# A change to a kernel

A Trainium2 kernel in Tile for eight cores. Each change is traced through the code before it is run; then its result is given, and at the end why.

## The inputs

From the reference program:

~~~python
D_MODEL = 1024
BATCH = 1
SEQ = 1024
DEPTH = 2
N_A_LAYERS = DEPTH // 2
N_B_LAYERS = DEPTH - N_A_LAYERS
MLSTM_HEADS = 8
MLSTM_QK_DIM = D_MODEL // 2 // MLSTM_HEADS
MLSTM_V_DIM = D_MODEL // MLSTM_HEADS
MLSTM_CHUNK = 64
MLSTM_SPLITS = [MLSTM_HEADS * MLSTM_QK_DIM, MLSTM_HEADS * MLSTM_QK_DIM, MLSTM_HEADS * MLSTM_V_DIM,
                MLSTM_HEADS * MLSTM_V_DIM, MLSTM_HEADS, MLSTM_HEADS]
MLSTM_IN = sum(MLSTM_SPLITS)
FOX_HEADS = 16
FOX_HEAD_DIM = D_MODEL // FOX_HEADS
FOX_BLOCK = 128
D_FF = 2816
CONV_WIDTH = 3
EPS = 1e-6
kernel_name = 'hybrid_mlstm_fox_yoco_trunk'
_drawn_inputs = setup_float32
def setup_float32(seed: int = 0) -> dict:
    key = jax.random.key(0)
    ks = jax.random.split(key, 24)
    D, H = D_MODEL, MLSTM_HEADS
    f32 = jnp.float32
    def nrm(k, shape, scale):
        return jax.random.normal(k, shape, f32) * scale
    def gain(k, shape):
        return 1.0 + 0.05 * jax.random.normal(k, shape, f32)
    x = jax.random.normal(ks[0], (BATCH, SEQ, D), f32)
    norm_mix_pre = gain(ks[1], (DEPTH, D))
    norm_mix_post = gain(ks[2], (DEPTH, D))
    norm_ffn_pre = gain(ks[3], (DEPTH, D))
    norm_ffn_post = gain(ks[4], (DEPTH, D))
    mlstm_w_in = nrm(ks[5], (N_A_LAYERS, D, MLSTM_IN), D ** -0.5)
    mlstm_b_gate = jnp.concatenate([
        nrm(ks[6], (N_A_LAYERS, H), 0.1),
        jax.random.uniform(ks[7], (N_A_LAYERS, H), f32, minval=3.0, maxval=6.0)], axis=-1)
    mlstm_norm = gain(ks[8], (N_A_LAYERS, H * MLSTM_V_DIM))
    mlstm_w_out = nrm(ks[9], (N_A_LAYERS, H * MLSTM_V_DIM, D), (H * MLSTM_V_DIM) ** -0.5)
    kv_norm = gain(ks[10], (D,))
    kv_w = nrm(ks[11], (D, 2 * D + FOX_HEADS), D ** -0.5)
    kv_b_f = jax.random.uniform(ks[12], (FOX_HEADS,), f32, minval=1.0, maxval=6.0)
    fox_w_qg = nrm(ks[13], (N_B_LAYERS, D, 2 * D), D ** -0.5)
    fox_w_out = nrm(ks[14], (N_B_LAYERS, D, D), D ** -0.5)
    ffn_w_up = nrm(ks[15], (DEPTH, D, 2 * D_FF), D ** -0.5)
    ffn_conv_w = nrm(ks[16], (DEPTH, CONV_WIDTH, 2 * D_FF), CONV_WIDTH ** -0.5)
    ffn_conv_b = nrm(ks[17], (DEPTH, 2 * D_FF), 0.02)
    ffn_w_down = nrm(ks[18], (DEPTH, D_FF, D), D_FF ** -0.5)
    return {'x': x, 'norm_mix_pre': norm_mix_pre, 'norm_mix_post': norm_mix_post,
            'norm_ffn_pre': norm_ffn_pre, 'norm_ffn_post': norm_ffn_post,
            'mlstm_w_in': mlstm_w_in, 'mlstm_b_gate': mlstm_b_gate, 'mlstm_norm': mlstm_norm,
            'mlstm_w_out': mlstm_w_out, 'kv_norm': kv_norm, 'kv_w': kv_w, 'kv_b_f': kv_b_f,
            'fox_w_qg': fox_w_qg, 'fox_w_out': fox_w_out, 'ffn_w_up': ffn_w_up,
            'ffn_conv_w': ffn_conv_w, 'ffn_conv_b': ffn_conv_b, 'ffn_w_down': ffn_w_down}
def setup_float32(seed=0):
    import zlib
    import numpy as np
    out = dict(_drawn_inputs(seed))
    spreads = {}
    factors = {}
    for name, (base, spread) in spreads.items():
        noise = np.random.default_rng([zlib.crc32(name.encode()), seed]).standard_normal(out[name].shape)
        drawn = base * np.exp(spread * noise) if base else spread * noise
        out[name] = __import__('jax').numpy.asarray(drawn.astype(out[name].dtype))
    for name, factor in factors.items():
        out[name] = (out[name] * factor).astype(out[name].dtype)
    return out
def setup_inputs():
    return {k: jnp.asarray(v).astype(jnp.bfloat16) for k, v in setup_float32(0).items()}
~~~

## The kernel

This version passes the check below. Parts that the changes do not touch are left out, as marked.

~~~python
from contextlib import ExitStack
from concourse import bass, mybir
F32 = mybir.dt.float32
BF = mybir.dt.bfloat16
ACT = mybir.ActivationFunctionType
ALU = mybir.AluOpType
AX = mybir.AxisListType
G8 = [list(range(8))]
EPS = 1e-6
D = 1024
NEG = -1.0e30
SEGS = ((0, 512), (512, 384), (896, 128))
# ... lines 13 to 16 left out
def kernel(tc, ins, outs):
    nc = tc.nc
    pid = nc.partition_id()
    V, A, P, T, Y = nc.vector, nc.scalar, nc.gpsimd, nc.tensor, nc.sync
    sync_dep = mybir.DependencyInfo(mybir.DependencyClass.Sync, mybir.DependencyReason.DATA)
    with ExitStack() as es:
        cst = es.enter_context(tc.sbuf_pool(name="cst", bufs=1))
        wts = es.enter_context(tc.sbuf_pool(name="wts", bufs=1))
        reg = es.enter_context(tc.sbuf_pool(name="reg", bufs=1))
        rg2 = es.enter_context(tc.sbuf_pool(name="rg2", bufs=1))
        act = es.enter_context(tc.sbuf_pool(name="act", bufs=1))
# ... lines 28 to 37 stand in the diff
            return reg.tile(shape, dt, name=name, tag=name, offset=off)
        def r2tile(shape, dt, name, off):
            return rg2.tile(shape, dt, name=name, tag=name, offset=off)
        def after(inst, *deps):
            for d in deps:
                if d is not None:
                    tc.add_manual_dep(inst.ins, d.ins.name, sync_dep, reason="dma_gate")
            return inst
        A.preload_act_table_set("natural_log_exp_and_others")
        x_sb = cst.tile([128, D], BF, name="x_sb")
        Y.dma_start(out=x_sb[:], in_=ins["x"][0])
        nrow = cst.tile([40, 128], BF, name="nrow")
        A.dma_start(out=nrow[0:16, :], in_=ins["norm_mix_pre"].rearrange("l (k p) -> (l k) p", p=128))
# ... lines 51 to 59 left out
        bgb = cst.tile([128, 16], BF, name="bgb")
        Y.dma_start(out=bgb[:], in_=ins["mlstm_b_gate"][0:1, :].partition_broadcast(128))
        mnw = cst.tile([128, 128], BF, name="mnw")
        Y.dma_start(out=mnw[:], in_=ins["mlstm_norm"][0:1, :].partition_broadcast(128))
        ones = cst.tile([128, 128], F32, name="ones")
        V.memset(ones[:], 1.0)
        idf = cst.tile([128, 128], F32, name="idf")
        P.affine_select(idf[:], ones[:], pattern=[[-1, 128]], compare_op=ALU.is_equal, fill=0.0, base=0, channel_multiplier=1)
        idb = cst.tile([128, 128], BF, name="idb")
        V.tensor_copy(idb[:], idf[:])
        mhalf = cst.tile([128, 8], F32, name="mhalf")
        V.memset(mhalf[:], -0.5)
        def rstd(src, name):
            r = sml.tile([128, src.shape[-1]], F32, name=name)
            P.tensor_tensor(r[:], src, mhalf[:, 0 : src.shape[-1]], ALU.pow)
            return r
        def diag(r, name, r2=None):
            d = tmp.tile([128, 128], BF, name=name, tag=name)
            if r2 is None:
                V.tensor_scalar(d[:], idb[:], r, None, ALU.mult)
            else:
                V.tensor_scalar(d[:], idb[:], r, r2, ALU.mult, ALU.mult)
            return d
        def junk():
            return tmp.tile([128, 1024], BF, name="jk", tag="jk", bufs=1)
        def warm(n):
            w = tp_tile([128, 512], F32, "warm")
            for _ in range(n):
                T.matmul(w[:], idb[:], x_sb[:, 0:512], start=True, stop=True)
        def stats(proj, wb, name, xres=None):
            st = sml.tile([128, 3, 4], F32, name="st")
            V.memset(st[:, :, 3:4], 0.0)
            V.memset(st[:, 0, 3:4], EPS)
            yw = act.tile([128, D], BF, name=name + "yw", tag="yw")
            for q, (c, n) in enumerate(SEGS):
                sl = slice(c, c + n)
                y = proj(q)
                ys = tmp.tile([128, 512], BF, name="ys", tag="ys", bufs=1)
                A.copy(ys[:, 0:n], y)
                j = junk()
                A.activation(j[:, 0:n], y, ACT.Square, scale=1.0 / 32, accum_out=st[:, 0, q : q + 1])
                V.tensor_tensor(yw[:, sl], ys[:, 0:n], wb[:, sl], ALU.mult)
# ... lines 102 to 108 stand in the diff
                    V.tensor_tensor_reduce(j[:, 0:n], yw[:, sl], yw[:, sl], 1.0 / D, 0.0, ALU.mult, ALU.add, st[:, 1, q : q + 1])
                V.tensor_tensor_reduce(j[:, 0:n], yw[:, sl], xres[:, sl], 2.0 / D, 0.0, ALU.mult, ALU.add, st[:, 2, q : q + 1])
            sm = sml.tile([128, 3], F32, name="sm")
            k = 3 if xres is not None else 1
            V.tensor_reduce(sm[:, 0:k], st[:, 0:k, :], AX.X, ALU.add)
            return yw, sm
        def turned(xb, dB, yw=None, dA=None):
            hps = [tp_tile([128, 4, 128], F32, "hps") for _ in range(2)]
            for kt in range(8):
                sl = slice(kt * 128, kt * 128 + 128)
                o = hps[kt // 4][:, kt % 4, :]
                T.matmul(o, xb[:, sl], dB[:], start=True, stop=yw is None)
# ... lines 121 to 131 stand in the diff
            s1 = sml.tile([128, 1], F32, name="s1")
            V.scalar_tensor_tensor(s1[:], u[:], r[:], s0, ALU.mult, ALU.add)
            t1 = sml.tile([128, 1], F32, name="t1")
            V.tensor_scalar(t1[:], s1[:], 0.0, EPS, ALU.max, ALU.add)
            r2 = rstd(t1[:], "r2")
            dB = diag(r2[:], "dB")
            dA = diag(r[:], "dA", r2[:])
            return r, yw, s1, turned(xb, dB, yw, dA)
        def update(r, yw, xres, name):
            x1 = xres if name != "a" else act.tile([128, D], F32, name=name + "x", tag="xr")
            x1b = act.tile([128, D], BF, name=name + "xb", tag="xb")
            V.scalar_tensor_tensor(x1[:], yw[:], r[:], xres[:], ALU.mult, ALU.add)
            A.copy(x1b[:], x1[:])
            return x1, x1b
        def gather(hps, wcol):
            halls = [rtile([128, 8, 256], BF, f"hall{p}", p * 4096) for p in range(4)]
            srcs = [r2tile([128, 256], BF, f"hs{p}", 512 * p) for p in range(4)]
            if wcol is None:
                for p in range(2):
                    A.copy(srcs[p][:], hps[0][:, 2 * p : 2 * p + 2, :])
                    V.tensor_copy(srcs[2 + p][:], hps[1][:, 2 * p : 2 * p + 2, :])
            else:
                for p in range(2):
                    for q in range(2):
                        kt = 2 * p + q
                        A.activation(
                            srcs[p][:, q * 128 : q * 128 + 128], hps[0][:, kt, :], ACT.Copy, scale=ncol[:, wcol + kt : wcol + kt + 1]
                        )
                    V.tensor_tensor(
                        srcs[2 + p][:].rearrange("p (k t) -> p k t", k=2),
                        hps[1][:, 2 * p : 2 * p + 2, :],
                        ncol[:, wcol + 4 + 2 * p : wcol + 6 + 2 * p].unsqueeze(2).broadcast_to([128, 2, 128]),
# ... lines 164 to 174 left out
        def hrhs(halls, kt, hf):
            o = (kt % 2) * 128
            return halls[kt // 2][:, 4 * hf : 4 * hf + 4, o : o + 128]
        def hlhs(halls, kt, r):
            o = (kt % 2) * 128
            return halls[kt // 2][:, r, o : o + 128]
# ... lines 181 to 184 left out
        def out_proj(mixA, wo, then=None):
            def seg(q):
                c, n = SEGS[q]
                y = mm_tile("yo")
                for r in range(8):
                    m = T.matmul(y[:, 0:n], mixA[:, r, :], wo[:, r, c : c + n], start=r == 0, stop=r == 7)
                if q == 0 and then:
                    then(m)
                return y[:, 0:n]
            return seg
# ... lines 195 to 223 left out
        PAIRS = {0: ((0, 1), (2, 3)), 1: ((0, 1), (2, 3), (4, 5), (6, 7))}
        def piece(i, hf):
            t0 = max(128 * i, 512 * hf)
# ... lines 227 to 235 left out
        s0 = cst.tile([128, 1], F32, name="s0")
# ... lines 237 to 243 left out
        hps = turned(x_sb, dB)
        H = gather(hps, 0)
# ... lines 246 to 252 left out
        mkrb = cst.tile([128, 128], BF, name="mkrb")
# ... lines 254 to 262 left out
        vps = [mm_tile("vps0"), mm_tile("vps1")]
        qk = mm_tile("qkps")
        first_mm = None
        for kt in range(8):
            for r in range(8):
                c0 = (r % 4) * 256
                m = T.matmul(vps[r // 4][:, c0 : c0 + 130], hlhs(H, kt, r), win[:, kt, 256:386], start=kt == 0 and c0 % 512 == 0, stop=kt == 7 and c0 % 512 > 0)
                first_mm = first_mm or m
            for hf in range(2):
                T.matmul(qk[:, hf * 512 : hf * 512 + 512], win[:, kt, 0:128], hrhs(H, kt, hf), start=kt == 0, stop=kt == 7)
        after(Y.dma_start(out=win[:, :, 128:256], in_=w_in[:, :, bass.ds(pid * 128 + 2048, 128)]), first_mm)
        wo = [wts.tile([128, 8, D], BF, name="wo0", tag="wo")]
# ... lines 275 to 278 left out
        def load_up(l, c, *dep):
            w = wts.tile([128, 8, 512], BF, name=f"wup{l}_{c}", tag=f"wup{c}")
            src = ins["ffn_w_up"][l].rearrange("(k p) c -> p k c", p=128)
            for gv in range(2):
                c0 = gv * 2816 + c * 256
                after(Y.dma_start(out=w[:, :, gv * 256 : gv * 256 + 256], in_=src[:, :, c0 : c0 + 256]), *dep)
            return w
        def load_down(l, c, *dep):
            w = rtile([128, 2, D], BF, f"wdn{l}_{c}", c * 4096)
            src = ins["ffn_w_down"][l].rearrange("(f p) d -> p f d", p=128)
            after(Y.dma_start(out=w[:], in_=src[:, 2 * c : 2 * c + 2, :]), *dep)
            return w
        wpost = []
        def load_wpost(nm, l, *dep):
            t = cst.tile([128, D], BF, name=f"{nm}{l}", tag="wpost", bufs=2)
            after(Y.dma_start(out=t[:], in_=ins[nm][l : l + 1, :].partition_broadcast(128)), *dep)
            wpost.append(t)
# ... lines 296 to 302 stand in the diff
        bfx = cst.tile([128, 2], BF, name="bfx")
        Y.dma_start(out=bfx[:], in_=ins["kv_b_f"].rearrange("(o c) -> o c", o=1)[:, bass.ds(pid * 2, 2)].partition_broadcast(128))
        load_wpost("norm_ffn_post", 0)
        wup[0] += [load_up(0, 1)]
        wkq = wts.tile([128, 8, 514], BF, name="wkq", tag="wqk")
        kvw = ins["kv_w"].rearrange("(k p) c -> p k c", p=128)
        qgw = ins["fox_w_qg"][0].rearrange("(k p) c -> p k c", p=128)
        Y.dma_start(out=wkq[:, :, 0:128], in_=kvw[:, :, bass.ds(pid * 128, 128)])
        Y.dma_start(out=wkq[:, :, 128:256], in_=kvw[:, :, bass.ds(pid * 128 + 1024, 128)])
        Y.dma_start(out=wkq[:, :, 256:258], in_=kvw[:, :, bass.ds(pid * 2 + 2048, 2)])
        Y.dma_start(out=wkq[:, :, 258:386], in_=qgw[:, :, bass.ds(pid * 128 + 1024, 128)])
        Y.dma_start(out=wkq[:, :, 386:514], in_=qgw[:, :, bass.ds(pid * 128, 128)])
        wup[0] += [load_up(0, c) for c in range(2, 4)]
        mnh = cst.tile([128, 128], F32, name="mnh")
        sgw = r2tile([128, 8, 128], BF, "sgw", 6208)
        def o_proj(ops, rs):
            for r in rs:
                for kt in range(8):
                    T.matmul(ops[:, r % 4 * 128 : r % 4 * 128 + 128], hlhs(H, kt, r), win[:, kt, 128:256], start=kt == 0, stop=kt == 7)
        vaug = r2tile([128, 8, 130], BF, "vaug", 4096)
        V.memset(vaug[:, :, 128:129], 1.0)
        bgf = cst.tile([128, 2], F32, name="bgf")
# ... lines 325 to 327 left out
        for rg in range(2):
            pv = vps[rg][:].rearrange("p (r c) -> p r c", c=256)
            V.tensor_tensor(
                gz[:, 4 * rg : 4 * rg + 4, :], pv[:, :, 128:130], bgf[:].unsqueeze(1).broadcast_to([128, 4, 2]), ALU.add
            )
        opa = tp_tile([128, 512], F32, "opa")
        o_proj(opa, (0, 1))
        lf = log_sigmoid(gz[:, :, 1], 8, "lm")
        for rg in range(2):
            pv = vps[rg][:].rearrange("p (r c) -> p r c", c=256)
            A.copy(vaug[:, rg * 4 : rg * 4 + 4, 0:128], pv[:, :, 0:128])
        qT = rtile([64, D], BF, "qT", 24576)
        kT = rtile([64, D], BF, "kT", 26624)
        V.tensor_scalar(qT[:, 0:512], qk[0:64, 0:512], 0.125, None, ALU.mult)
# ... lines 342 to 345 left out
        a3 = sml.tile([128, 24], BF, name="a3")
        split3(ac[:], lambda k: a3[:, 8 * k : 8 * k + 8], "sa")
        atp = tp_tile([24, 128], BF, "atp")
        T.transpose(atp[:], a3[:], idb[:])
        aT = sml.tile([24, 128], BF, name="aT")
        V.tensor_copy(aT[:], atp[:])
        abc = mm_tile("abc")
        for b in range(8):
            T.matmul(abc[:, b * 128 : b * 128 + 128], sel24[:, b, :], aT[:], start=True, stop=True)
        opb = mm_tile("opb")
        o_proj(opb, (4, 5, 6, 7))
        tpn = tp_tile([128, 40], BF, "tpn")
        T.transpose(tpn[:], nrow[:], idb[:40, :40])
        Mb = rtile([128, D], F32, "Mb", 16384)
        for hf in range(2):
            sl = slice(hf * 512, hf * 512 + 512)
            V.tensor_tensor_scan(
                Mb[:, sl], ones[:, 0:1].broadcast_to([128, 512]), abc[:, sl], 0.0 if hf == 0 else Mb[:, 511:512], ALU.mult, ALU.max
            )
        A.copy(kT[:, 0:512], qk[64:128, 0:512])
        A.activation(qT[:, 512:1024], qk[0:64, 512:1024], ACT.Copy, scale=0.125)
# ... lines 367 to 373 stand in the diff
        enm = act.tile([128, 8], F32, name="enm")
        def st_unit(hf, pi):
            ps = mm_tile("stp")
            dx = rtile([128, D], BF, f"dx{pi % 2}", 28672 + 2048 * (pi % 2))
            pt = rtile([128, D], BF, f"pt{hf}{pi}", 32768 + 2048 * (2 * hf + pi))
            o = 0
            for i in PAIRS[hf][pi]:
                t0, w = piece(i, hf)
                T.matmul(ps[:, o : o + w], kT[:, 128 * i : 128 * i + 128], qT[:, t0 : t0 + w], start=True, stop=True)
                A.activation(dx[:, o : o + w], Mb[:, t0 : t0 + w], ACT.Exp, bias=ac[:, i : i + 1], scale=-1.0)
                if 128 * i >= 512 * hf:
                    dd = dx[:, o : o + 128]
                    P.affine_select(dd, dd, pattern=[[1, 128]], compare_op=ALU.is_ge, fill=0.0, base=0, channel_multiplier=-1)
                where[hf][i] = (pt, o, t0)
                o += w
            V.tensor_tensor(pt[:, 0:o], ps[:, 0:o], dx[:, 0:o], ALU.mult)
        def exp_neg_m():
            md = rtile([128, 8, 128], F32, "md", 20480)
            P.tensor_tensor(
                md[:], Mb[:].rearrange("p (j c) -> p j c", c=128), idf[:].unsqueeze(1).broadcast_to([128, 8, 128]), ALU.mult
            )
            def rest():
                mt = sml.tile([128, 8], F32, name="mt")
                V.tensor_reduce(mt[:], md[:], AX.X, ALU.add)
                V.tensor_tensor(mt[:], Ff[:, 0, :], mt[:], ALU.add)
                A.activation(enm[:], mt[:], ACT.Exp, scale=-1.0)
            return rest
        def num(hf):
            nps = [mm_tile("nps")] if hf == 0 else [mm_tile("npa"), mm_tile("npb")]
            for jj in range(4):
                jb = 4 * hf + jj
                for i in range(jb + 1):
                    pt, o, t0 = where[hf][i]
                    c = o + 128 * jb - t0
                    T.matmul(nps[jj // 2 if hf else 0][:, jj * 256 : jj * 256 + 129], pt[:, c : c + 128], vaug[:, i, 0:129], start=i == 0, stop=i == jb)
            return nps
        def head_norm(hf, nps):
            ss4 = sml.tile([128, 4], F32, name="ss4")
            den = sml.tile([128, 4], F32, name="den")
            for jj in range(4):
                nv = nps[jj // 2 if hf else 0][:].rearrange("p (j c) -> p j c", c=256)
                j = junk()
                A.activation(j[:, 0:128], nv[:, jj, 0:128], ACT.Square, accum_out=ss4[:, jj : jj + 1])
                if jj == 1 or jj == 3:
                    A.activation(den[:, jj - 1 : jj + 1], nv[:, jj - 1 : jj + 1, 128], ACT.Abs)
            V.tensor_tensor(den[:], den[:], enm[:, 4 * hf : 4 * hf + 4], ALU.max)
            V.scalar_tensor_tensor(den[:], den[:], EPS, den[:], ALU.mult, ALU.mult)
            V.scalar_tensor_tensor(den[:], ss4[:], 1.0 / 128, den[:], ALU.mult, ALU.add)
            return rstd(den[:], "r4")
        def head_out(hf, nps, ff):
            hs = tmp.tile([128, 4, 128], BF, name="hs", tag="ho")
            tpt = tp_tile([128, 512], BF, "hst")
            for jj in range(4):
                nv = nps[jj // 2 if hf else 0][:].rearrange("p (j c) -> p j c", c=256)
                V.scalar_tensor_tensor(hs[:, jj, :], nv[:, jj, 0:128], ff[:, jj : jj + 1], sgw[:, 4 * hf + jj, :], ALU.mult, ALU.mult)
            for jj in range(4):
                T.transpose(tpt[:, jj * 128 : jj * 128 + 128], hs[:, jj, :], idb[:])
            tv = tpt[:].rearrange("p (j c) -> p j c", c=128)
            if hf == 0:
                V.tensor_copy(hsT[:, 0:4, :], tv)
                return None
            return A.copy(hsT[:, 4:8, :], tv)
# ... lines 436 to 441 stand in the diff
        st_unit(1, 2)
# ... lines 443 to 472 stand in the diff
            hb = act.tile([128, 8, 2], BF, name=name + "hb", tag="hb")
            for g in range(2):
                gate_dma = V.tensor_tensor(
                    hb[:, 4 * g : 4 * g + 4, :],
                    hps[g][:, :, 126:128],
                    ncol[:, wcol + 4 * g : wcol + 4 * g + 4].unsqueeze(2).broadcast_to([128, 4, 2]),
                    ALU.mult,
                )
# ... lines 481 to 485 left out
            hT = r2tile([128, 8, 130], BF, name + "hT", 5632)
            V.tensor_tensor(
                hT[:, 4:8, 2:130], hps[1][:], ncol[:, wcol + 4 : wcol + 8].unsqueeze(2).broadcast_to([128, 4, 128]), ALU.mult
            )
            for kt in range(4):
                A.activation(hT[:, kt, 2:130], hps[0][:, kt, :], ACT.Copy, scale=ncol[:, wcol + kt : wcol + kt + 1])
            warm(6)
# ... lines 493 to 495 left out
            gall = r2tile([128, 22, 128], BF, name + "g", 0)
            def gate(c, ys):
                gl = tmp.tile([128, 2, 128], F32, name="gl", tag="gl")
                A.activation(gl[:], ys[0][:], ACT.Gelu_apprx_tanh)
                (V if c == NCH - 1 else P).tensor_tensor(gall[:, 2 * c : 2 * c + 2, :], gl[:], ys[1][:], ALU.mult)
            prev = None
            for c in range(NCH):
                u = mm_tile("up")
# ... lines 504 to 512 left out
                for gv in range(2):
# ... lines 514 to 516 left out
                    for q in range(2):
                        ft = gv * 22 + 2 * c + q
                        w0, w1, w2, wb = (cw[l][:, j, ft : ft + 1] for j in range(4))
                        if gv == 0:
                            A.activation(y[:, q, :], us[:, q, 2:130], ACT.Identity, bias=wb, scale=w2)
                        else:
                            (V if c == NCH - 1 else P).tensor_scalar(y[:, q, :], us[:, q, 2:130], w2, wb, ALU.mult, ALU.add)
                    for q in range(2):
                        ft = gv * 22 + 2 * c + q
                        w0, w1, w2, wb = (cw[l][:, j, ft : ft + 1] for j in range(4))
                        V.scalar_tensor_tensor(y[:, q, :], us[:, q, 1:129], w1, y[:, q, :], ALU.mult, ALU.add)
                    for q in range(2):
                        ft = gv * 22 + 2 * c + q
                        w0, w1, w2, wb = (cw[l][:, j, ft : ft + 1] for j in range(4))
                        V.scalar_tensor_tensor(y[:, q, :], us[:, q, 0:128], w0, y[:, q, :], ALU.mult, ALU.add)
# ... lines 532 to 535 left out
            A.preload_act_table_set("natural_log_exp_and_others")
            def seg(q):
                c, n = SEGS[q]
                y2 = mm_tile("ydn")
                for f in range(22):
                    T.matmul(y2[:, 0:n], gall[:, f, :], wdn[l][f // 2][:, f % 2, c : c + n], start=f == 0, stop=f == 21)
                return y2[:, 0:n]
            return seg, res
        wdn = []
        def mid0(halo):
            wup[0] += [load_up(0, c, halo) for c in range(6, NCH)]
            wdn.append([load_down(0, c, halo) for c in range(NCH)])
            wo.append(wts.tile([128, 8, D], BF, name="wo1", tag="wo"))
            load_wpost("norm_mix_post", 1)
            load_wo(wo[1], ins["fox_w_out"][0], halo)
# ... lines 551 to 573 stand in the diff
        bfxf = cst.tile([128, 2], F32, name="bfxf")
        V.tensor_copy(bfxf[:], bfx[:])
        c6 = act.tile([128, 8, 2, 32], BF, name="c6")
        V.memset(c6[:], 0.0)
# ... lines 578 to 587 stand in the diff
        kTh = [rtile([99, D], BF, f"kTh{h}", 16384 + 2048 * h) for h in range(2)]
        qTh = [[rtile([99, 512], BF, f"qTh{h}{hf}", 20480 + 1024 * (2 * h + hf)) for hf in range(2)] for h in range(2)]
        for h in range(2):
            P.memset(kTh[h][64:96, :], 0.0)
            P.memset(kTh[h][64:65, :], 1.0)
# ... lines 593 to 678 stand in the diff
                jb = 4 * hf + jj
                for i in range(jb + 1):
                    pt, o, t0 = where2[h, hf, i]
                    c = o + 128 * jb - t0
                    T.matmul(op[:, jj, 0:65], pt[:, c : c + 128], va2[:, i, h, 0:65], start=i == 0, stop=i == jb)
            rs = sml.tile([128, 4], F32, name="rs")
            V.reciprocal(rs[:], op[:, :, 64])
            for jj in range(4):
                V.scalar_tensor_tensor(
                    og[hf][:, jj, h * 64 : h * 64 + 64], op[:, jj, 0:64], rs[:, jj : jj + 1], sg[:, 4 * hf + jj, h * 64 : h * 64 + 64], ALU.mult, ALU.mult
                )
        def turn(hf):
            tpt = tp_tile([128, 512], BF, "ogt")
# ... lines 692 to 714 stand in the diff
        r = rstd(sm[:, 0:1], "r1")
        outv = outs[0][0].rearrange("(r p) f -> p r f", p=128)
        fins = [rtile([128, 8, 512], BF, f"fin{p}", 8192 * p) for p in range(2)]
        xo = act.tile([128, D], BF, name="xo", tag="xb")
        for p in range(2):
            sl = slice(p * 512, p * 512 + 512)
            V.scalar_tensor_tensor(xo[:, sl], yw[:, sl], r[:], x3[:, sl], ALU.mult, ALU.add)
        with tc.collective(replica_groups=G8, shared_outs=[f[:] for f in fins], sems=2) as cc:
# ... lines 723 to 732 left out
~~~

## The check

Each version is built for the chip and then run in the instruction-level simulator with its race detector on. The run must end, and the outputs must be finite and agree with the reference within bounds. A version can fail by a data race, a semaphore race, a deadlock, NaN or inf, wrong values, a read of memory that it has not written, or a refusal by the build. The simulator fills memory that was never written with NaN and refuses most reads of bytes that still belong to an earlier tile. Tile gives a tile its slot at its first write; tiles of one tag take their slots in the order in which the code first writes them, while other ready work may be reordered; a deadlock over slots is found when the kernel is built.

## Change 1, to the kernel above

~~~diff
--- before.py
+++ after.py
@@ -28,10 +28,17 @@
         tmp = es.enter_context(tc.sbuf_pool(name="tmp", bufs=2))
         sml = es.enter_context(tc.sbuf_pool(name="sml", bufs=2))
         es.enter_context(tc.manual_schedule())
-        mmp = es.enter_context(tc.psum_pool(name="mmp", bufs=3))
+        mmp = es.enter_context(tc.psum_pool(name="mmp", bufs=1))
         tpp = es.enter_context(tc.psum_pool(name="tpp", bufs=2))
+        turn_of = {"mm": 0, "lo": 0, "hi": 0}
         def mm_tile(name):
-            return mmp.tile([128, 1024], F32, name=name, tag="mm")
+            k = turn_of["mm"]
+            turn_of["mm"] += 1
+            return mmp.tile([128, 1024], F32, name=f"{name}_{k}", offset=4096 * (k % 3))
+        def bank(name, which):
+            k = turn_of[which]
+            turn_of[which] += 1
+            return mmp.tile([128, 512], F32, name=f"{name}_{which}{k}", offset=2048 * (k % 3 + (3 if which == "hi" else 0)))
         def tp_tile(shape, dt, name):
             return tpp.tile(shape, dt, name=name, tag="tp")
         def rtile(shape, dt, name, off):
@@ -102,7 +109,7 @@
                 if xres is None:
                     continue
                 j = tmp.tile([128, 512], BF, name="jv", tag="jv", bufs=1)
-                if q == 2:
+                if q:
                     j2 = junk()
                     A.activation(j2[:, 0:n], yw[:, sl], ACT.Square, scale=1.0 / 32, accum_out=st[:, 1, q : q + 1])
                 else:
@@ -121,11 +128,9 @@
                 if yw is not None:
                     T.matmul(o, yw[:, sl], dA[:], start=False, stop=True)
             return hps
-        def post(proj, xres, xb, s0, wb, name, fill=None):
+        def post(proj, xres, xb, s0, wb, name):
             yw, sm = stats(proj, wb, name, xres)
-            if fill:
-                fill()
-            warm(10)
+            warm(8)
             r = rstd(sm[:, 0:1], "r1")
             u = sml.tile([128, 1], F32, name="u")
             V.scalar_tensor_tensor(u[:], sm[:, 1:2], r[:], sm[:, 2:3], ALU.mult, ALU.add)
@@ -296,7 +301,7 @@
         load_wpost("norm_mix_post", 0)
         load_wo(wo[0], ins["mlstm_w_out"][0])
         wup = [[load_up(0, 0)]]
-        cwr = act.tile([44, 2, 4, 128], BF, name="cwr", tag="yw")
+        cwr = act.tile([44, 2, 4, 128], BF, name="cwr", tag="xb")
         for l in range(2):
             Y.dma_start(out=cwr[:, l, 0:3, :], in_=ins["ffn_conv_w"][l].rearrange("j (t p) -> t j p", p=128))
             Y.dma_start(out=cwr[:, l, 3, :], in_=ins["ffn_conv_b"][l].rearrange("(t p) -> t p", p=128))
@@ -367,7 +372,6 @@
         A.copy(kT[:, 512:1024], qk[64:128, 512:1024])
         th = act.tile([128, D], BF, name="th", tag="xr")
         A.activation(th[:, 0:512], opa[:], ACT.Tanh, scale=0.5)
-        A.activation(th[:, 512:1024], opb[:, 0:512], ACT.Tanh, scale=0.5)
         hsT = r2tile([128, 8, 128], BF, "hsT", 0)
         hsA = r2tile([128, 8, 128], BF, "hsA", 2048)
         where = [{}, {}]
@@ -436,6 +440,11 @@
         st_unit(0, 0)
         st_unit(0, 1)
         m_rest = exp_neg_m()
+        A.activation(th[:, 512:1024], opb[:, 0:512], ACT.Tanh, scale=0.5)
+        V.tensor_scalar(mnh[:], mnw[:], 0.5, None, ALU.mult)
+        V.scalar_tensor_tensor(
+            sgw[:], th[:].rearrange("p (r c) -> p r c", c=128), 1.0, mnh[:].unsqueeze(1).broadcast_to([128, 8, 128]), ALU.add, ALU.mult
+        )
         st_unit(1, 0)
         n0 = num(0)
         st_unit(1, 1)
@@ -443,30 +452,25 @@
         st_unit(1, 3)
         m_rest()
         f0 = head_norm(0, n0)
-        V.tensor_scalar(mnh[:], mnw[:], 0.5, None, ALU.mult)
-        V.scalar_tensor_tensor(
-            sgw[:], th[:].rearrange("p (r c) -> p r c", c=128), 1.0, mnh[:].unsqueeze(1).broadcast_to([128, 8, 128]), ALU.add, ALU.mult
-        )
         n1 = num(1)
+        f1 = head_norm(1, n1)
         head_out(0, n0, f0)
-        f1 = head_norm(1, n1)
         ev = head_out(1, n1, f1)
         A.preload_act_table_set("gelu_apprx_tanh_and_others")
         a2a(hsA[:], hsT[:])
         wup[0] += [load_up(0, c, ev) for c in (4, 5)]
+        cw = []
+        for l in range(2):
+            c = cst.tile([128, 4, 44], F32, name=f"cw{l}")
+            cwp = tp_tile([128, 4, 44], BF, "cwp")
+            for g in range(4):
+                T.transpose(cwp[:, g, :], cwr[:, l, g, :], idb[:44, :44])
+            V.tensor_copy(c[:], cwp[:])
+            cw.append(c)
         V.tensor_copy(ncol[:, 16:40], tpn[:, 16:40])
         for kt in range(8):
             V.tensor_scalar(wkq[:, kt, 0:258], wkq[:, kt, 0:258], ncol[:, 32 + kt : 33 + kt], None, ALU.mult)
             V.tensor_scalar(wkq[:, kt, 258:514], wkq[:, kt, 258:514], ncol[:, 8 + kt : 9 + kt], None, ALU.mult)
-        cw = []
-        def conv_cols():
-            for l in range(2):
-                c = cst.tile([128, 4, 44], F32, name=f"cw{l}")
-                cwp = tp_tile([128, 4, 44], BF, "cwp")
-                for g in range(4):
-                    T.transpose(cwp[:, g, :], cwr[:, l, g, :], idb[:44, :44])
-                V.tensor_copy(c[:], cwp[:])
-                cw.append(c)
         hal = act.tile([128, 9, 16], BF, name="hal")
         V.memset(hal[:, 0:1, :], 0.0)
         def ffn(hps, l, wcol, name, mid, upd):
@@ -551,23 +555,29 @@
         def mid1(halo):
             load_wpost("norm_ffn_post", 1)
             wdn.append([load_down(1, c, halo) for c in range(NCH)])
-        warm(8)
-        r, yw, s1, hps = post(out_proj(hsA, wo[0]), x_sb, x_sb, s0[:], wpost[0], "a", conv_cols)
+        warm(5)
+        r, yw, s1, hps = post(out_proj(hsA, wo[0]), x_sb, x_sb, s0[:], wpost[0], "a")
         y1, (x1, x1b) = ffn(hps, 0, 16, "f0", mid0, lambda: update(r, yw, x_sb, "a"))
         r, yw, s2, hps = post(y1, x1, x1b, s1[:], wpost[1], "b")
         H = gather(hps, None)
         warm(9)
         x2, x2b = update(r, yw, x1, "b")
-        vps = [mm_tile("vps0"), mm_tile("vps1")]
-        kps = mm_tile("kps")
+        vps = [mmp.tile([128, 1024], F32, name=f"fvps{g}", offset=4096 * g) for g in range(2)]
+        kps = [mmp.tile([128, 512], F32, name=f"fkps{g}", offset=8192 + 2048 * g) for g in range(2)]
         first_mm = None
         for kt in range(8):
             for r_ in range(8):
                 c0 = (r_ % 4) * 256
-                m = T.matmul(vps[r_ // 4][:, c0 : c0 + 130], hlhs(H, kt, r_), wkq[:, kt, 128:258], start=kt == 0 and c0 % 512 == 0, stop=kt == 7 and c0 % 512 > 0)
+                m = T.matmul(
+                    vps[r_ // 4][:, c0 : c0 + 130],
+                    hlhs(H, kt, r_),
+                    wkq[:, kt, 128:258],
+                    start=kt == 0 and c0 % 512 == 0,
+                    stop=kt == 7 and c0 % 512 > 0,
+                )
                 first_mm = first_mm or m
             for hf in range(2):
-                T.matmul(kps[:, hf * 512 : hf * 512 + 512], wkq[:, kt, 0:128], hrhs(H, kt, hf), start=kt == 0, stop=kt == 7)
+                T.matmul(kps[hf][:], wkq[:, kt, 0:128], hrhs(H, kt, hf), start=kt == 0, stop=kt == 7)
         wup.append([load_up(1, c, first_mm) for c in range(NCH)])
         va2 = r2tile([128, 8, 2, 66], BF, "va2", 4096)
         V.memset(va2[:, :, :, 64:65], 2.0)
@@ -578,10 +588,10 @@
         c6v = c6[:].rearrange("p b h c -> p h b c")
         fz = act.tile([128, 2, 8], F32, name="fz")
         for rg in range(2):
-            pv = vps[rg][:].rearrange("p (r c) -> p r c", c=256)
+            pv_ = vps[rg][:].rearrange("p (r c) -> p r c", c=256)
             V.tensor_tensor(
                 fz[:, :, 4 * rg : 4 * rg + 4].rearrange("p h b -> p b h"),
-                pv[:, :, 128:130],
+                pv_[:, :, 128:130],
                 bfxf[:].unsqueeze(1).broadcast_to([128, 4, 2]),
                 ALU.add,
             )
@@ -593,86 +603,93 @@
             for hf in range(2):
                 P.memset(qTh[h][hf][64:96, :], 0.0)
                 P.memset(qTh[h][hf][96:99, :], 1.0)
-        qps = [tp_tile([128, 512], F32, "qps0")]
-        def q_proj(hf, kts):
+        q1 = tp_tile([128, 512], F32, "q1")
+        def q_proj(ps, hf, kts):
             for kt in kts:
-                T.matmul(qps[hf][:, 0:512], wkq[:, kt, 386:514], hrhs(H, kt, hf), start=kt == 0, stop=kt == 7)
-        q_proj(0, range(5))
+                T.matmul(ps[:], wkq[:, kt, 386:514], hrhs(H, kt, hf), start=kt == 0, stop=kt == 7)
+        q_proj(q1, 1, range(5))
         lf2 = log_sigmoid(fz[:].rearrange("p h b -> p (h b)"), 16, "lx")
-        A.copy(kTh[0][0:64, 0:512], kps[0:64, 0:512])
+        A.copy(kTh[0][0:64, 0:512], kps[0][0:64, :])
+        A.copy(kTh[0][0:64, 512:1024], kps[1][0:64, :])
         Cc = cumsum(lf2[:], 2, "lx")
-        q_proj(0, range(5, 8))
-        qps.append(mm_tile("qps1"))
-        q_proj(1, range(4))
-        for rg in range(2):
-            pv = vps[rg][:].rearrange("p (r c) -> p r c", c=256)
-            for h in range(2):
-                A.copy(va2[:, 4 * rg : 4 * rg + 4, h, 0:64], pv[:, :, h * 64 : h * 64 + 64])
-        sg = r2tile([128, 8, 128], BF, "sgx", 6208)
-        gps = mm_tile("gps")
-        def g_proj(rs):
-            for r_ in rs:
-                for kt in range(8):
-                    T.matmul(gps[:, r_ * 128 : r_ * 128 + 128], hlhs(H, kt, r_), wkq[:, kt, 258:386], start=kt == 0, stop=kt == 7)
+        q_proj(q1, 1, range(5, 8))
+        A.copy(kTh[1][0:64, 0:512], kps[0][64:128, :])
+        A.copy(kTh[1][0:64, 512:1024], kps[1][64:128, :])
+        A.activation(qTh[0][1][0:64, :], q1[0:64, :], ACT.Copy, scale=0.125)
+        A.activation(qTh[1][1][0:64, :], q1[64:128, :], ACT.Copy, scale=0.125)
+        q0 = mmp.tile([128, 512], F32, name="q0", offset=8192)
+        q_proj(q0, 0, range(4))
         nC = sml.tile([128, 2, 8], F32, name="nC")
         V.tensor_scalar(nC[:], Cc[:], -1.0, None, ALU.mult)
         split3(nC[:], lambda k: c6v[:, :, :, k], "sc")
         ctp = tp_tile([35, 1024], BF, "ctp")
         for b in range(8):
             T.transpose(ctp[:, b * 128 : b * 128 + 128], c6[:, b, :, :].rearrange("p h c -> p (h c)")[:, 0:35], idb[:])
-        q_proj(1, range(4, 8))
-        V.tensor_copy(kTh[1][0:64, 0:512], kps[64:128, 0:512])
-        A.copy(kTh[0][0:64, 512:1024], kps[0:64, 512:1024])
-        A.copy(kTh[0][96:99, 0:512], ctp[0:3, 0:512])
-        V.tensor_copy(kTh[1][96:99, 0:512], ctp[32:35, 0:512])
-        A.copy(kTh[0][96:99, 512:1024], ctp[0:3, 512:1024])
-        V.tensor_copy(kTh[1][96:99, 512:1024], ctp[32:35, 512:1024])
-        A.activation(qTh[0][1][0:64, :], qps[1][0:64, 0:512], ACT.Copy, scale=0.125)
-        A.activation(kTh[1][0:64, 512:1024], kps[64:128, 512:1024], ACT.Copy)
-        A.activation(qTh[1][1][0:64, :], qps[1][64:128, 0:512], ACT.Copy, scale=0.125)
-        A.activation(qTh[0][0][0:64, :], qps[0][0:64, :], ACT.Copy, scale=0.125)
-        A.activation(qTh[1][0][0:64, :], qps[0][64:128, :], ACT.Copy, scale=0.125)
+        q_proj(q0, 0, range(4, 8))
+        V.tensor_copy(kTh[0][96:99, 0:512], ctp[0:3, 0:512])
+        V.tensor_copy(kTh[0][96:99, 512:1024], ctp[0:3, 512:1024])
+        A.copy(kTh[1][96:99, :], ctp[32:35, :])
+        for rg in range(2):
+            pv_ = vps[rg][:].rearrange("p (r c) -> p r c", c=256)
+            for h in range(2):
+                A.copy(va2[:, 4 * rg : 4 * rg + 4, h, 0:64], pv_[:, :, h * 64 : h * 64 + 64])
+        A.preload_act_table_set("exp_and_others")
+        A.activation(qTh[0][0][0:64, :], q0[0:64, :], ACT.Copy, scale=0.125)
+        A.activation(qTh[1][0][0:64, :], q0[64:128, :], ACT.Copy, scale=0.125)
+        sg = r2tile([128, 8, 128], BF, "sgx", 6208)
+        gps = [tp_tile([128, 512], F32, "gps0"), mmp.tile([128, 512], F32, name="gps1", offset=10240)]
+        def g_proj(r_):
+            for kt in range(8):
+                T.matmul(
+                    gps[r_ // 4][:, r_ % 4 * 128 : r_ % 4 * 128 + 128], hlhs(H, kt, r_), wkq[:, kt, 258:386], start=kt == 0, stop=kt == 7
+                )
+        def g_out(g):
+            th = junk()
+            A.activation(th[:, 0:512], gps[g][:], ACT.Tanh, scale=0.5)
+            P.tensor_scalar(sg[:, 4 * g : 4 * g + 4, :].rearrange("p r c -> p (r c)"), th[:, 0:512], 1.0, None, ALU.add)
         def pass1(h, hf):
-            mx = sml.tile([128, 4], F32, name="mx")
-            def block(jj):
-                jb = 4 * hf + jj
-                ps = mm_tile("s1")
-                w = 128 * jb + 128
-                for c0 in range(0, w, 512):
-                    cn = min(512, w - c0)
-                    last = c0 + cn == w
-                    T.matmul(
-                        ps[:, c0 : c0 + cn], qTh[h][hf][:, 128 * jj : 128 * jj + 128], kTh[h][:, c0 : c0 + cn], start=True, stop=not last
-                    )
-                    if last:
-                        T.matmul(ps[:, w - 128 : w], idb[:], mkrb[:], start=False, stop=True)
-                V.tensor_reduce(mx[:, jj : jj + 1], ps[:, 0:w], AX.X, ALU.max)
+            mx = sml.tile([128, 4, 2], F32, name="mx")
+            nmb = sml.tile([128, 4], BF, name="nmb")
+            def block(jj, c0):
+                w = min(512, 128 * (4 * hf + jj) + 128 - c0)
+                last = c0 == 512 * hf
+                ps = bank("s1", "lo")
+                T.matmul(ps[:, 0:w], qTh[h][hf][:, 128 * jj : 128 * jj + 128], kTh[h][:, c0 : c0 + w], start=True, stop=not last)
+                if last:
+                    T.matmul(ps[:, w - 128 : w], idb[:], mkrb[:], start=False, stop=True)
+                V.tensor_reduce(mx[:, jj, c0 // 512 : c0 // 512 + 1], ps[:, 0:w], AX.X, ALU.max)
+            def neg():
+                if hf:
+                    V.tensor_tensor(mx[:, :, 0], mx[:, :, 0], mx[:, :, 1], ALU.max)
+                V.tensor_scalar(nmb[:], mx[:, :, 0], -1.0, None, ALU.mult)
             def rows():
-                nmb = sml.tile([128, 4], BF, name="nmb")
-                V.tensor_scalar(nmb[:], mx[:], -1.0, None, ALU.mult)
                 mr = tp_tile([128, 512], F32, "mr")
                 for jj in range(4):
                     T.matmul(mr[64:65, jj * 128 : jj * 128 + 128], nmb[:, jj : jj + 1], idb[:], start=True, stop=True)
                 A.copy(qTh[h][hf][64:65, :], mr[64:65, :])
-            return [lambda jj=jj: block(jj) for jj in range(4)], rows
+            blocks = [lambda jj=jj, c0=c0: block(jj, c0) for jj in range(4) for c0 in ((0, 512) if hf else (0,))]
+            return blocks, neg, rows
         og = [tmp.tile([128, 4, 128], BF, name=f"og{hf}", tag="ho") for hf in range(2)]
         ogT = r2tile([128, 8, 128], BF, "ogT", 0)
         where2 = {}
         def pass2(h, hf):
-            def pair(pi):
-                ps = mm_tile("s2")
-                pt = rtile([128, D], BF, f"pf{h}{pi}", 24576 + 2048 * (4 * h + pi))
+            def group(gi, ids):
+                ps = bank("s2", "hi")
+                pt = rtile([128, 512], BF, f"pf{h}{gi}", 24576 + 1024 * (8 * h + gi))
                 o = 0
-                for i in PAIRS[hf][pi]:
+                for i in ids:
                     t0, w = piece(i, hf)
                     dg = 128 * i >= 512 * hf
-                    T.matmul(ps[:, o : o + w], kTh[h][:, 128 * i : 128 * i + 128], qTh[h][hf][:, t0 - 512 * hf : t0 - 512 * hf + w], start=True, stop=not dg)
+                    T.matmul(
+                        ps[:, o : o + w], kTh[h][:, 128 * i : 128 * i + 128], qTh[h][hf][:, t0 - 512 * hf : t0 - 512 * hf + w], start=True, stop=not dg
+                    )
                     if dg:
                         T.matmul(ps[:, o : o + 128], idb[:], mktb[:], start=False, stop=True)
                     where2[h, hf, i] = (pt, o, t0)
                     o += w
                 A.activation(pt[:, 0:o], ps[:, 0:o], ACT.Exp)
-            return [lambda pi=pi: pair(pi) for pi in range(len(PAIRS[hf]))]
+            ids = ((0,), (1,), (2, 3)) if hf == 0 else ((0,), (1,), (2,), (3,), (4,), (5,), (6, 7))
+            return [lambda gi=gi, x=x: group(gi, x) for gi, x in enumerate(ids)]
         def pv(h, hf):
             op = tp_tile([128, 4, 66], F32, "op")
             for jj in range(4):
@@ -692,23 +709,49 @@
             for jj in range(4):
                 T.transpose(tpt[:, jj * 128 : jj * 128 + 128], og[hf][:, jj, :], idb[:])
             A.copy(ogT[:, 4 * hf : 4 * hf + 4, :], tpt[:].rearrange("p (j c) -> p j c", c=128))
-        (a00, r00), (a10, r10), (a01, r01), (a11, r11) = pass1(0, 0), pass1(1, 0), pass1(0, 1), pass1(1, 1)
-        b00, b10, b01, b11 = pass2(0, 0), pass2(1, 0), pass2(0, 1), pass2(1, 1)
-        def g_out():
-            th = junk()
-            A.activation(th[:], gps[:], ACT.Tanh, scale=0.5)
-            P.tensor_scalar(sg[:].rearrange("p r c -> p (r c)"), th[:], 1.0, None, ALU.add)
-        g = [lambda k=k: g_proj((k,)) for k in range(8)]
-        order = [g[0], g[1], a01[0], g[2], a01[1], g[3], a01[2], g[4], a01[3], g[5], a11[0], r01, g[6], a11[1], g[7], g_out, b01[0]]
-        order += [a11[2], b01[1], a11[3], b01[2], a00[0], r11, b01[3], a00[1], b11[0], a00[2], b11[1], a00[3], lambda: pv(0, 1)]
-        order += [b11[2], r00, a10[0], b11[3], a10[1], b00[0], a10[2], b00[1], a10[3], lambda: pv(1, 1), r10, lambda: pv(0, 0)]
-        order += [b10[0], b10[1], lambda: turn(1), lambda: pv(1, 0), lambda: turn(0)]
-        for step in order:
-            step()
+        def weave(*lists):
+            steps = sorted((k / len(x), n, k) for n, x in enumerate(lists) for k in range(len(x)))
+            for _, n, k in steps:
+                lists[n][k]()
+        (a01, n01, r01), (a11, n11, r11), (a00, n00, r00), (a10, n10, r10) = (pass1(h, hf) for hf in (1, 0) for h in (0, 1))
+        b01, b11, b00, b10 = (pass2(h, hf) for hf in (1, 0) for h in (0, 1))
+        g = [lambda k=k: g_proj(k) for k in range(8)]
+        for k in range(4):
+            g[k]()
+        weave(a01[0:4], g[4:6])
+        g_out(0)
+        weave(a01[4:8], g[6:8])
+        n01()
+        a11[0]()
+        g_out(1)
+        a11[1]()
+        r01()
+        weave(a11[2:8], b01[0:5])
+        n11()
+        weave(a00[0:2], b01[5:6])
+        r11()
+        weave(a00[2:4], b01[6:7], b11[0:2])
+        n00()
+        a10[0]()
+        r00()
+        pv(0, 1)
+        weave(a10[1:4], b11[2:6])
+        n10()
+        b11[6]()
+        b00[0]()
+        r10()
+        weave(b00[1:3], b10[0:1])
+        pv(1, 1)
+        b10[1]()
+        b10[2]()
+        turn(1)
+        pv(0, 0)
+        pv(1, 0)
+        turn(0)
         A.preload_act_table_set("gelu_apprx_tanh_and_others")
         ogA = r2tile([128, 8, 128], BF, "ogA", 2048)
         a2a(ogA[:], ogT[:])
-        warm(8)
+        warm(6)
         r, yw, s3, hps = post(out_proj(ogA, wo[1]), x2, x2b, s2[:], wpost[2], "c")
         y3, (x3, _) = ffn(hps, 1, 24, "f1", mid1, lambda: update(r, yw, x2, "c"))
         yw, sm = stats(y3, wpost[3], "l")
~~~

### Trace

1. Hunks in the diff's order.
 - Pools: `mmp` goes from `bufs=3` with tag "mm" to `bufs=1` with explicit offsets. `mm_tile` is placed at `4096 * (k % 3)`; the new `bank` places 2 KiB tiles at 0/2048/4096 ("lo") or 6144/8192/10240 ("hi").
 - `stats`: `if q:` sends the Square for q = 1 and 2 to the scalar engine.
 - `post`: `fill` goes and the warm count changes.
 - `cwr`: tag "yw" becomes "xb".
 - Second Tanh, `mnh` and `sgw`: moved between `m_rest = exp_neg_m()` and `st_unit(1, 0)`.
 - `f1` is placed before `head_out(0, ...)`; `cw` is built inline.
 - Fox part: `fvps`, `fkps`, `q1`, `q0`, `gps`, then `pass1`, `pass2` and `weave` rewritten on 2 KiB banks.

2. PSUM space. `mmp` spans 3 × 4096 = 12288 bytes and the "hi" banks end at 10240 + 2048 = 12288. `tpp` takes two 2 KiB banks. The sum is 16384 bytes, exactly the 16 KiB per partition that the Trainium skill gives. The space fits.

3. What the pool change does to slot choice. Before, three tiles of tag "mm" could be live and a new one took whichever slot was free. Now tile k has one fixed place, that of tile k-3. Question: is any mm tile still to be read when the third tile after it is first written?

4. First trips, with k relative to `vps0` = 0 (an mm tile in a left-out line would shift these numbers). `vps1` = 1, `qk` = 2, `abc` = 3 over `vps0`, `opb` = 4 over `vps1`. The last reads of `vps` are the `A.copy(vaug[...], pv[:, :, 0:128])` pair, written before `abc`. `st_unit(0, 0)` = 5 lies over `qk`, whose last printed read `A.copy(kT[:, 512:1024], qk[64:128, 512:1024])` comes earlier. `st_unit(0, 1)` = 6 lies over `abc`, read out by the scan. `st_unit(1, 0)` = 7 lies over `opb`, and the moved Tanh reading `opb[:, 0:512]` now stands just before it. These are in order.

5. Middle trips. `n0 = num(0)` takes one tile, `nps = [mm_tile("nps")] if hf == 0`, k = 8, offset 4096 × 2 = 8192. Then `st_unit(1, 1)` is k = 9 at 0, `st_unit(1, 2)` is k = 10 at 4096, and `st_unit(1, 3)` is k = 11 at 8192. The distance from `nps` to the third unit is three whatever the starting count, since each `st_unit` makes exactly one `ps = mm_tile("stp")` and nothing between makes another. So `st_unit(1, 3)` has the very bytes of `nps`.

6. Has `nps` been read by then? Its readers are in `head_norm(0, n0)` (Square and Abs on the scalar engine) and in `head_out(0, n0, f0)`: `V.scalar_tensor_tensor(hs[:, jj, :], nv[:, jj, 0:128], ...)`. The printed order is `st_unit(1, 3)`, `m_rest()`, `f0 = head_norm(0, n0)`, `n1 = num(1)`, `f1`, `head_out(0, n0, f0)`. All readers stand after the new tile's first write, so the tile is still live.

7. The chain by engine, with `tc.manual_schedule()` in force, taken here to keep the written order.
 - TensorE: the first matmul of `st_unit(1, 3)` into `ps` needs 8192..12287 free, so it waits for the release of `nps`.
 - VectorE: `V.tensor_tensor(pt[:, 0:o], ps[:, 0:o], dx[:, 0:o], ALU.mult)` waits for those matmuls.
 - VectorE later in the same queue: the four `scalar_tensor_tensor` reads of `nps` in `head_out(0)`. The Trainium skill states that VectorE's queue is strict FIFO, so they sit behind the multiply.
 - The release of `nps` needs those four reads, which closes the cycle.
 There is a second cycle: `num(1)` is written before `head_out(0)`, reads `pt13`, and `head_norm(1)` on VectorE needs its result, also ahead of the `nps` reads.

8. Could the tile at an explicit offset avoid the wait? Were the write let through, `head_norm(0)` would read bytes that belong to the newer tile, which is a refused read rather than a pass. Only a scheduler that lifts `head_norm(0)` and `head_out(0)` ahead of the VectorE multiply would escape; those instructions depend on `enm`, `sgw` and `f0`, none of which needs `st_unit(1, 3)`. A manual schedule argues against such lifting. In the old pool the case was harmless: with `nps` holding one slot, the slot of `st_unit(1, 1)` was free again.

9. `num(1)`: `npa` = 12 over `st_unit(1, 1)`, `npb` = 13 over `st_unit(1, 2)`; both were already multiplied out. No further collision there.

10. `tpp`: `tpn` stays live until `V.tensor_copy(ncol[:, 16:40], tpn[:, 16:40])`. `hst`, `hst` and two `cwp` tiles pass through the other slot, each read before the next is written. That pool keeps its shared tag, so any free slot serves.

11. `cwr` under "xb": it is read by the transposes before `post`, and `x1b` comes only in `update`. Its size, 2 × 4 × 128 × 2 = 2048 bytes, equals that of `x1b`.

12. Fox banks. `q0` at 8192 lies over `fkps0`, after both copies of `kps[0]`; `gps1` at 10240 lies over `fkps1`, likewise. The first "lo" tiles lie over `fvps`, whose `va2` copies precede `pass1`. The "hi" tiles at 6144, 8192 and 10240 follow the reads of `fvps1`, `q0` and, through `g_out(1)` before `b01[0]`, `gps1`. Each "lo" tile is reduced within its own block and each "hi" tile exponentiated within its own group, so the rotation of three holds. `exp_and_others` holds both exp and tanh by the Trainium skill.

13. Operands: the scores are read from PSUM by V and A only; P reads `th` and writes `sg`, both in SBUF. `mx[:, :, 1]` is used only for hf = 1, where both columns are written. `where2` for (6, 7) has widths 256 + 128 = 384, within a bank. These are sound.

14. Weighing. The one fault found is that `st_unit(1, 3)` is pinned to the bytes of `nps` while VectorE must finish with the new tile before it reaches the reads that free the old one. It does not depend on the unseen lines, since the distance of three is fixed by printed code. A slot wait that cannot be met is expected at build time, as a deadlock. A refused read is the lesser alternative, and a pass needs reordering across the manual schedule.

Verdict before the run: it deadlocks (chance of passing: 11 in 100).

### Result

The version deadlocked.

~~~text
concourse.bass_interp.DeadlockException: Deadlock detected!
Tile stp_11_554 (needed by I-557, InstMatmult from kernel.py::386) is waiting for a slot of tag 'offset=8192 bytes=4096 bufs=1 align_bytes=32' of pool 'mmp' (bufs=1); all of that tag's slots are held by nps_8_525.
If the tiles on a line above must be live at the same time, raise bufs= for their tag or give some of them another tag.
If tiles on the same bytes must be live at the same time, give one of them other bytes, for example with offset= or a larger ring window.
Core 0, ins I-560, InstMatmult from kernel.py::386 deadlocked waiting for instruction I-557, InstMatmult from kernel.py::386 to start in instruction I-560
Core 0, ins I-563, InstTensorTensor from kernel.py::393 deadlocked waiting for instruction I-560, InstMatmult from kernel.py::386 to complete in instruction I-563
Core 0, ins I-563, InstTensorTensor from kernel.py::393 deadlocked waiting for instruction I-557, InstMatmult from kernel.py::386 to complete in instruction I-563
Core 0, ins I-565, InstTensorReduce from kernel.py::401 deadlocked waiting for instruction I-563, InstTensorTensor from kernel.py::393 to start in instruction I-565
Core 0, ins I-566, InstTensorTensor from kernel.py::402 deadlocked waiting for instruction I-565, InstTensorReduce from kernel.py::401 to complete in instruction I-566
Core 0, ins I-567, InstActivation from kernel.py::403 deadlocked waiting for instruction I-566, InstTensorTensor from kernel.py::402 to complete in instruction I-567
Core 0, ins I-571, InstActivation from kernel.py::420 deadlocked waiting for instruction I-567, InstActivation from kernel.py::403 to start in instruction I-571
Core 0, ins I-573, InstActivation from kernel.py::420 deadlocked waiting for instruction I-571, InstActivation from kernel.py::420 to start in instruction I-573
Core 0, ins I-574, InstActivation from kernel.py::422 deadlocked waiting for instruction I-573, InstActivation from kernel.py::420 to start in instruction I-574
[cut]
~~~

## Trying a fix

Steps 5 to 7 found this fault: `stp_11_554` at `offset=8192 bytes=4096` wants the bytes that `nps_8_525` holds, and I-563 is the multiply ahead of its readers. Both `head_norm(0, n0)` and `head_out(0, n0, f0)` must precede `st_unit(1, 3)`; another offset would only shift the clash towards `num(1)`.

~~~diff
--- before.py
+++ after.py
@@ -450,10 +450,10 @@
         st_unit(1, 1)
         st_unit(1, 2)
-        st_unit(1, 3)
         m_rest()
         f0 = head_norm(0, n0)
+        head_out(0, n0, f0)
+        st_unit(1, 3)
         n1 = num(1)
         f1 = head_norm(1, n1)
-        head_out(0, n0, f0)
         ev = head_out(1, n1, f1)
         A.preload_act_table_set("gelu_apprx_tanh_and_others")
~~~

All readers of `nps` now stand before tile 11's first write, and none needs its product. Tiles 12 and 13 still lie over the consumed tiles 9 and 10; `hst` can use the slot that `opa` left. Offsets and sizes are unchanged. One later forward wait remains: `b10[0]` rewrites `pf10` before `pv(1, 1)` is written, but TensorE can reach those reads without that exponential, so no cycle is expected. Faults in left-out lines are the remaining risk. Chance of passing: 84 in 100.

The patched version passed the check.

The run confirms that the build and the check accept the new order, with the `pf10` wait left alone; the patched version was not run on a chip. The patch cures the fault but gives up `head_norm(1, n1)` before `head_out(0, n0, f0)` and puts `st_unit(1, 3)` behind its transposes. "would only shift the clash" is false: at offset 0 the tile of `st_unit(1, 3)` would wait only for the multiply of tile 9, and `npa` at 0 and `npb` at 4096 would wait only for multiplies written before `num(1)`. "must" holds only for offset 8192.

## Why change 1 failed

The deciding rule comes from the message: a tile at fixed bytes waits until the holder of those bytes is released, even when other bytes of the pool are already free. The wait becomes a deadlock here because readers of the holder stand behind instructions that need the new tile. In the starting kernel `bufs=3` under tag "mm" protected these lines, because the tile of `st_unit(1, 3)` could take any free slot.

On a chip. The build stops while the instructions are being ordered, so no program exists and nothing reaches a chip.

The trace in hindsight. The forecast was right. Steps 5 to 7 decided it, and the message settles step 4's doubt about an unseen mm tile before this point. Step 7 closes the cycle through VectorE's reads in `head_out(0)`; the printed chain runs on through `m_rest()` to the scalar queue, where `head_norm(0)` stands: `kernel.py::420` and `::422` are its Square and Abs. Both bear on the same release. Step 7 took the written order as given and step 8 leaned on it; the message shows no lifting past the wait. The Fox banks of step 12 stand unchanged in the patched version, which passed.

To carry over. When a rotating PSUM pool becomes fixed offsets taken modulo three, check for each tile that none of its readers stands, in its own engine's queue or through its inputs, behind an instruction that needs the third tile after it. Writing every reader before that tile's first write is the simple way to be sure; a reader written later is harmless where its engine can reach it without the new tile, as with `pf10`.
